# A change to a kernel

A Trainium2 kernel in raw Bass. Each change is traced through the code before it is run; then its result is given, and at the end why.

## The inputs

From the reference program:

~~~python
D_MODEL = 1024
BATCH = 1
SEQ = 512
DEPTH = 1
N_MEM = 256
POOL_WIDTH = D_MODEL
POOL_WINDOWS = (2, 4, 8, 16)
POOL_GROUPS = len(POOL_WINDOWS)
POOL_GROUP_DIM = POOL_WIDTH // POOL_GROUPS
LRU_WIDTH = D_MODEL
LRU_HEADS = 8
LRU_HEAD_DIM = LRU_WIDTH // LRU_HEADS
LRU_CONV = 4
LRU_C = 8.0
SCONV_WIDTH = D_MODEL
SCONV_K = 3
N_BRANCH = 3
SPLIT_POINTS = (POOL_WIDTH,
                POOL_WIDTH + LRU_WIDTH,
                POOL_WIDTH + LRU_WIDTH + SCONV_WIDTH,
                POOL_WIDTH + LRU_WIDTH + 2 * SCONV_WIDTH,
                POOL_WIDTH + LRU_WIDTH + 3 * SCONV_WIDTH)
IN_COLS = POOL_WIDTH + LRU_WIDTH + 3 * SCONV_WIDTH + N_BRANCH * D_MODEL
X_HEADS = 4
X_HEAD_DIM = D_MODEL // X_HEADS
D_FF = -(-8 * D_MODEL // (3 * 256)) * 256
ALPHA = (2 * DEPTH) ** 0.25
BETA = (8 * DEPTH) ** -0.25
LN_EPS = 1e-5
kernel_name = "hybrid_pool_rglru_shortconv_deepnorm"
~~~

The reference program's inputs, by name, type and shape:

~~~text
x: float32 [1, 512, 1024]
mem: float32 [1, 256, 1024]
w_in: float32 [1, 1024, 8192]
b_in: float32 [1, 8192]
pool_w: float32 [1, 4, 256, 256]
pool_scale: float32 [1, 1024]
lru_conv_w: float32 [1, 4, 1024]
lru_conv_b: float32 [1, 1024]
lru_w_r: float32 [1, 8, 128, 128]
lru_b_r: float32 [1, 1024]
lru_w_i: float32 [1, 8, 128, 128]
lru_b_i: float32 [1, 1024]
lru_lambda: float32 [1, 1024]
lru_w_out: float32 [1, 1024, 1024]
sconv_w: float32 [1, 3, 1024]
sconv_w_out: float32 [1, 1024, 1024]
w_mix_out: float32 [1, 1024, 1024]
xa_w_q: float32 [1, 1024, 1024]
xa_w_k: float32 [1, 1024, 1024]
xa_w_v: float32 [1, 1024, 1024]
xa_w_o: float32 [1, 1024, 1024]
ffn_w_gate: float32 [1, 1024, 2816]
ffn_w_up: float32 [1, 1024, 2816]
ffn_w_down: float32 [1, 2816, 1024]
ln_g: float32 [1, 3, 1024]
ln_b: float32 [1, 3, 1024]
~~~

## The kernel

This version passes the check below. Parts that the changes do not touch are left out, as marked.

~~~python
from contextlib import ExitStack
import concourse.bass as bass
from concourse import mybir
ALU = mybir.AluOpType
ACT = mybir.ActivationFunctionType
AX = mybir.AxisListType
F32 = mybir.dt.float32
F32R = mybir.dt.float32r
P = 128
SPLIT_SLOTS = 4
RAW_SLOTS = 2
LOOKAHEAD = SPLIT_SLOTS - 1
# ... lines 13 to 23 left out
    def __init__(self, sem, credit=0):
        self.sem, self.credit = sem, credit
    def done(self, n):
        return n + (1 + self.credit)
def hybrid_layer(nc, x, mem, w_in, b_in, pool_w, pool_scale, lru_conv_w, lru_conv_b, lru_w_r, lru_b_r,
                 lru_w_i, lru_b_i, lru_lambda, lru_w_out, sconv_w, sconv_w_out, w_mix_out, xa_w_q,
                 xa_w_k, xa_w_v, xa_w_o, ffn_w_gate, ffn_w_up, ffn_w_down, ln_g, ln_b, out):
    _, SEQ, D = x.shape
# ... lines 32 to 35 left out
    KT = D // P
# ... lines 37 to 47 left out
    A_BODY = len(A_ORDER)
    A_ITERS = GROUPS
    B_SET, B_SETS, B_OUTS = 7, 6, 8
    Y_SETS = (B_SETS, B_SETS + 1)
    Y_FIRST = B_SET * B_SETS + B_OUTS
    B_STEPS = Y_FIRST + 2 * B_SET
    F_FIRST, F_SET, F_SETS = 4, 7, (HT - 2) // 2
# ... lines 55 to 57 left out
    B0 = A0 + A_BODY * A_ITERS
# ... lines 59 to 63 left out
    G_FIRST, G_SET, G_SETS, G_GROUP = 8, 7, 2, 8
    G_PLAIN = HT - G_GROUP
    STEPS = G0 + G_PLAIN + G_SET * G_SETS
    with ExitStack() as ctx:
        def sb(name, shape, dt=F32, where=ctx):
            return where.enter_context(nc.sbuf_tensor(name, shape, dt))
        def signal(name, credit=0):
            return Signal(ctx.enter_context(nc.semaphore(name)), credit)
# ... lines 72 to 102 left out
        with ExitStack() as scope:
            sb("to_xb", [P, 48], F32, scope)
            xb = sb("xb", [P, 4, 4, 256], F32R, scope)
        act32 = sb("act32", [P, KT, SEQ])
        sb("past_xb", [P, 64])
        TILES = KT * SEQ
        with ExitStack() as scope:
# ... lines 110 to 128 left out
        with ExitStack() as scope:
# ... lines 130 to 132 left out
        with ExitStack() as scope:
            sb("to_rows", [P, 5 * TILES + 1024 + 3 * SEQ + 48], F32, scope)
            rows = sb("rows", [P, 2, P], F32, scope)
            tok1 = sb("tok1", [P, POOL_PAD], F32, scope)
        with ExitStack() as scope:
            sb("to_gates", [P, 2 * TILES], F32, scope)
            gates = sb("gates", [P, 2, KT, SEQ], F32, scope)
# ... lines 140 to 147 stand in the diff
            lru_l = sb("lru_l", [P, KT, SEQ], F32R, scope)
            cnv_l = sb("cnv_l", [P, KT, SEQ], F32R, scope)
        with ExitStack() as scope:
# ... lines 151 to 164 stand in the diff
            sb("to_memT", [P, T_AT + 16 - 4 * TILES - MT * D], F32, scope)
            memT_h = sb("memT_h", [P, KT, M], F32R, scope)
            memT_l = sb("memT_l", [P, KT, M], F32R, scope)
            pT_h = sb("pT_h", [P, MT, SEQ], F32R, scope)
            pT_l = sb("pT_l", [P, MT, SEQ], F32R, scope)
        with ExitStack() as scope:
# ... lines 171 to 175 left out
        with ExitStack() as scope:
# ... lines 177 to 191 left out
        with ExitStack() as scope:
# ... lines 193 to 197 left out
        ps = ctx.enter_context(nc.psum_tensor("ps", [P, 8, 512], F32))
        kept = nc.dram_tensor("kept", [2, KT - 2, P, SEQ], F32, kind="Internal").ap()
        x_in = [ctx.enter_context(nc.semaphore(f"x_in{t}")) for t in range(TT)]
        rows_in = ctx.enter_context(nc.semaphore("rows_in"))
        rows_in_act = ctx.enter_context(nc.semaphore("rows_in_act"))
        a_in = [ctx.enter_context(nc.semaphore(f"a_in{n}")) for n in range(8)]
        lru_kept = ctx.enter_context(nc.semaphore("lru_kept"))
        cnv_kept = ctx.enter_context(nc.semaphore("cnv_kept"))
        lru_back = ctx.enter_context(nc.semaphore("lru_back"))
        cnv_back = ctx.enter_context(nc.semaphore("cnv_back"))
        raw_in = [ctx.enter_context(nc.semaphore(f"raw_in{n}")) for n in range(RAW_SLOTS)]
        small_in = ctx.enter_context(nc.semaphore("small_in"))
        mem_in = ctx.enter_context(nc.semaphore("mem_in"))
        res_in = ctx.enter_context(nc.semaphore("res_in"))
        block_in = [ctx.enter_context(nc.semaphore(f"block_in{n}")) for n in range(6)]
        gate_in = [ctx.enter_context(nc.semaphore(f"gate_in{n}")) for n in range(6)]
        gb_in = ctx.enter_context(nc.semaphore("gb_in"))
        stored = ctx.enter_context(nc.semaphore("stored"))
        down_added = [ctx.enter_context(nc.semaphore(f"down_added{n}")) for n in range(3)]
        down_in = [ctx.enter_context(nc.semaphore(f"down_in{n}")) for n in range(8)]
        consts = signal("consts")
        ident_set = signal("ident_set")
        iv_done = signal("iv_done", 2)
        weights_used = signal("weights_used", SPLIT_SLOTS)
# ... lines 222 to 246 left out
        b_chain = signal("b_chain")
# ... lines 248 to 261 left out
        w_lo = signal("w_lo", SPLIT_SLOTS)
# ... lines 263 to 282 left out
        bs_sum = signal("bs_sum")
        bc_sum = signal("bc_sum")
        g0_used = signal("g0_used")
        br_lo = signal("br_lo")
        out_mul = signal("out_mul")
        out_add = signal("out_add")
# ... lines 289 to 319 left out
        FIRST = {"A": A0, "B": B0, "C": C0, "D": D0, "E": E0, "F": F0, "G": G0}
# ... lines 321 to 335 left out
        def w_at(phase, s):
            n = FIRST[phase] + s
            if 2 <= n < B0:
                return 48 if A_ORDER[n % A_BODY][:-1] in ("lru", "pool", "b") else 0
            if B0 + Y_FIRST <= n < C0:
# ... lines 341 to 348 left out
        def w_slot(w, phase, s, size=1024):
            at = w_at(phase, s)
            return w[:, ring(phase, s), at:at + size]
# ... lines 352 to 358 stand in the diff
        yt_of = (yt1f[:, 1], ytf[:, 1], ytf[:, 3], ytf[:, 5])
        def quarter(n):
            return raw[:, n // 2, n % 2 * 1024:(n % 2 + 1) * 1024].rearrange("p (k n) -> p k n", k=4)
        def a_step(i, name):
            return A_BODY * i + A_ORDER.index(name)
# ... lines 364 to 367 left out
        def as_at(i, n):
            return as_sum.done(4 * i + (1, 3, 2, 4).index(n))
# ... lines 370 to 372 left out
        def a_src(i, name):
            if name in ("pool_w", "ri"):
                half = ("pool_w", "ri").index(name)
                return raw[:, 1, 512 * half:512 * half + 512].rearrange("p (k n) -> p k n", k=2)
            return {"lru0": quarter(0), "lru1": quarter(1), "pool0": quarter(2), "pool1": quarter(3),
                    "b0": quarter(0), "b1": quarter(1), "P5": quarter(3), "P1": wx[:, W11], "P6": wx[:, W11],
# ... lines 379 to 383 left out
                return as_sum.sem, as_at(i, {"P5": 1, "P6": 2, "P7": 3, "P3": 4}[name])
# ... lines 385 to 396 left out
        A_POOL, A_CHAIN, A_D = 2, 4, 5
        def ri_bank(i, l, g):
            return A_POOL + g if l == 0 else m_bank(i) + 1 - g
# ... lines 400 to 410 stand in the diff
            return B_OUTS // 4 if s >= B_SETS else 0
        def b11_in(s):
            return gate_in[s % 2], 16 * (s // 2 + 1 + outs_between(s))
        def b21_in(s):
            return gate_in[2], 16 * (s + 1 + outs_between(s))
        def b12_in(s):
            return gate_in[3], 16 * (s + 1 + outs_between(s))
        def b22_in(s):
            return gate_in[4 + s % 2], 16 * (s // 2 + 1)
        def out_quarter(c):
            return c % 4 if c >= 4 else (0, 2, 1, 3)[c]
        def out_in(c):
            q = out_quarter(c)
            return gate_in[q], 16 * ((3, 3, 6, 6)[q] + c // 4 + 1)
        def b_step(s, product):
            if s == Y_SETS[0]:
                return Y_FIRST + "P1 P5 P6 P2 P7 - P4 P3".split().index(product)
            if s == Y_SETS[1]:
                return Y_FIRST + (5 if product == "P1" else 8 + "P6 P5 P7 P2 P4 P3".split().index(product))
            if product == "P1":
                return 0 if s == 0 else 1 + B_SET * (s - 1) + 4
            return 1 + B_SET * s + "P5 P6 P2 P7 P1 P4 P3".split().index(product)
        def out_step_no(c):
            return 1 + B_SET * (B_SETS - 1) + 4 if c == 0 else B_SET * B_SETS + c
        def b_used(s, product):
            return weights_used.done(B0 + b_step(s, product))
        def out_used(c):
            return weights_used.done(B0 + out_step_no(c))
        def bs_at(s, n):
            return bs_sum.done(4 * s + (1, 3, 2, 4).index(n))
        def bc_at(s, name):
# ... lines 442 to 448 stand in the diff
        def y_tiles(b, s, row, tok):
# ... lines 450 to 456 stand in the diff
            f = 4 * (s % 2) + 2 * row
            return gates[:, (1, 0, 1)[s // 2], f:f + 2, tok * 256:(tok + 1) * 256]
        def ba_bank(s):
            return (0, 3)[s % 2] if s < B_SETS else (6, 1)[s % 2]
        def bb_bank(s):
            return (1, 4)[s % 2] if s < B_SETS else (7, 2)[s % 2]
        def bd_bank(s):
            return (2, 5)[s % 2] if s < B_SETS else (0, 3)[s % 2]
# ... lines 465 to 472 left out
        def a11(s):
            return quarter(0)
        def a12(s):
            return quarter(1) if s % 2 == 0 else blocked(gb[:, 1, :])
        def a21(s):
            return quarter(2)
        def a22(s):
            return quarter(3) if s % 2 == 0 else blocked(gb[:, 0, :])
# ... lines 481 to 488 left out
        def f_step(s, product):
            if product == "P1":
                return F_FIRST if s == 0 else F_FIRST + 1 + F_SET * (s - 1) + 4
            order = "P2 P6 P5 P7 P1 P4 P3" if s < F_SETS - 1 else "P6 P5 P7 P2 P4 P3"
            return F_FIRST + 1 + F_SET * s + order.split().index(product)
# ... lines 494 to 497 left out
        def c_at(s, name):
            order = ("C11", "C22", "C12") if s < F_SETS - 1 else ("C22", "C11", "C12")
            return c_sum.done(3 * s + order.index(name))
        def silu_at(s, name):
            return silu_full.done(2 + 4 * (s // 2) + ("C11", "C22", "C21", "C12").index(name))
# ... lines 503 to 521 left out
        def gp_step(s, product):
            if product == "P1":
                return G_FIRST if s == 0 else G_FIRST + 1 + G_SET * (s - 1) + 4
            order = "P2 P6 P5 P7 P1 P4 P3" if s < G_SETS - 1 else "P6 P5 P7 P2 P4 P3"
# ... lines 526 to 530 left out
        def gc_at(s, name):
            order = ("C11", "C22", "C12") if s < G_SETS - 1 else ("C22", "C11", "C12")
# ... lines 533 to 555 left out
            return gw_sum.sem, gw_at(s, {"P5": 1, "P6": 2, "P7": 3, "P3": 4}[product])
# ... lines 557 to 593 left out
        def _(sp):
# ... lines 595 to 648 left out
                sp.wait_ge(w_lo.sem, a_low(i, "P5"))
                sp.wait_ge(as_sum.sem, as_at(i, 2))
                a_load(quarter(3), "pool", i + 1, 1, a_in[3])
                sp.wait_ge(w_lo.sem, a_low(i, "P7"))
# ... lines 653 to 659 left out
                sp.wait_ge(w_lo.sem, a_low(i, "P4"))
# ... lines 661 to 663 left out
                sp.wait_ge(w_lo.sem, a_low(i, "P3"))
# ... lines 665 to 668 left out
            def out_load(c):
                sp.dma_start(quarter(out_quarter(c)), cols(lru_w_out, c // 2 * COLS)[:, c % 2 * 4:c % 2 * 4 + 4, :]).then_inc(
                    out_in(c)[0], 16)
            def y_load(dst, s, row, half, sem):
                src = cols(sconv_w_out, (s - B_SETS) * 2 * COLS + row * COLS)[:, 4 * half:4 * half + 4, :]
                sp.dma_start(dst, src).then_inc(sem, 16)
            last = A_ITERS - 1
            sp.wait_ge(w_lo.sem, a_low(last, "P5"))
# ... lines 677 to 679 left out
            gate_load(b21(0), 0, 1, 0, b21_in(0)[0])
# ... lines 681 to 684 left out
            for s in range(1, B_SETS):
                sp.wait_ge(w_lo.sem, w_lo.done(B0 + b_step(s - 1, "P5")))
                sp.wait_ge(bs_sum.sem, bs_at(s - 1, 2))
                gate_load(b11(s), s, 0, 0, b11_in(s)[0])
                if s == 1:
                    sp.wait_ge(weights_used.sem, weights_used.done(B0 - 1))
                else:
                    sp.wait_ge(w_lo.sem, w_lo.done(B0 + b_step(s - 2, "P4")))
                gate_load(b22(s), s, 1, 1, b22_in(s)[0])
                sp.wait_ge(w_lo.sem, w_lo.done(B0 + b_step(s - 1, "P7")))
                gate_load(b21(s), s, 1, 0, b21_in(s)[0])
                sp.wait_ge(w_lo.sem, w_lo.done(B0 + b_step(s - 1, "P3")))
                gate_load(b12(s), s, 0, 1, b12_in(s)[0])
            sp.wait_ge(bs_sum.sem, bs_at(B_SETS - 1, 2))
            out_load(0)
            sp.wait_ge(w_lo.sem, w_lo.done(B0 + b_step(B_SETS - 1, "P7")))
            out_load(1)
            sp.wait_ge(bs_sum.sem, bs_at(B_SETS - 1, 4))
            out_load(2)
            sp.wait_ge(w_lo.sem, w_lo.done(B0 + b_step(B_SETS - 1, "P3")))
            out_load(3)
            for n in range(4, B_OUTS):
                before = [m for m in range(n) if out_quarter(m) == out_quarter(n)][-1]
                sp.wait_ge(w_lo.sem, w_lo.done(B0 + out_step_no(before)))
                out_load(n)
            s = Y_SETS[0]
            sp.wait_ge(w_lo.sem, w_lo.done(B0 + b_step(B_SETS - 2, "P4")))
            y_load(b22(s), s, 1, 1, b22_in(s)[0])
            sp.wait_ge(w_lo.sem, w_lo.done(B0 + out_step_no(4)))
            y_load(b11(s), s, 0, 0, b11_in(s)[0])
            sp.wait_ge(w_lo.sem, w_lo.done(B0 + out_step_no(6)))
            y_load(b21(s), s, 1, 0, b21_in(s)[0])
# ... lines 717 to 733 stand in the diff
                for n, w in enumerate((xa_w_k, xa_w_v, xa_w_q)):
                    load("D", 0, 3 * h + n, (col_slot(3 * h + n), cols(w, h * HD)))
            for n in range(KT // 2):
                load("E", 0, n, (row_slot(n), k_rows(xa_w_o, 2 * n)))
# ... lines 738 to 759 left out
                sp.wait_ge(w_lo.sem, w_lo.done(F0 + f_step(s - 2, "P4")))
# ... lines 761 to 766 left out
            sp.wait_ge(w_lo.sem, w_lo.done(F0 + f_step(F_SETS - 2, "P4")))
# ... lines 768 to 789 left out
            sp.wait_ge(w_lo.sem, w_lo.done(G0 + gp_step(1, "P7")))
# ... lines 791 to 800 left out
        def _(pool):
# ... lines 802 to 810 left out
            pool.wait_ge(weights_used.sem, a_used(A_ITERS - 1, "ri"))
            pool.dma_start(lru_f[:, 0:KT - 2, :], kept[0].rearrange("j p s -> p j s")).then_inc(lru_back, 16)
            pool.wait_ge(cnv_kept, 16 * (A_ITERS - 1))
# ... lines 814 to 820 stand in the diff
            pool.dma_start(xnat[:], x[0].rearrange("(t p) d -> p t d", p=P)).then_inc(res_in, 16)
            def load_gb(n):
                pool.dma_start(gb[:, 0, :], ln_g[0, n:n + 1, :].broadcast_to([P, D])).then_inc(gb_in, 16)
# ... lines 824 to 827 left out
            pool.wait_ge(w_lo.sem, w_lo.done(G0 + gp_step(0, "P7")))
            pool.wait_ge(w_lo.sem, w_lo.done(G0 + gp_step(0, "P4")))
            load_gb(2)
            def add_part(s, name, row, tok):
                pool.wait_ge(gc_sum.sem, gc_at(s, name))
                pool.dma_start(x_out(s, row, tok), two(kept_sums(s)[name]),
                               accum_op=ALU.add).then_inc(added(s, name)[0], 16)
            pool.wait_ge(plain_kept.sem, plain_kept.done(7))
            add_part(0, "C11", 0, 0)
            add_part(0, "C22", 1, 1)
            add_part(0, "C12", 0, 1)
            add_part(1, "C22", 1, 1)
            add_part(1, "C11", 0, 0)
            add_part(1, "C12", 0, 1)
        @block.tensor
        def _(pe):
# ... lines 844 to 995 left out
            def gate_1(s):
                if s >= 2:
                    pe.wait_ge(gate_full.sem, gate_at(s - 2, "C21"))
                product("B", b_step(s, "P1"), ba_bank(s), x_part(0, 0), True)
            def out_half(c):
# ... lines 1001 to 1005 left out
                if c == 2:
                    pe.wait_ge(bc_sum.sem, bc_at(B_SETS - 2, "C11"))
                    pe.wait_ge(gate_full.sem, gate_at(B_SETS - 2, "C21"))
                if c == 4:
                    pe.wait_ge(bc_sum.sem, bc_at(B_SETS - 2, "C12"))
                    pe.wait_ge(gate_full.sem, gate_at(B_SETS - 1, "C21"))
                if c == 6:
                    pe.wait_ge(bc_sum.sem, bc_at(B_SETS - 1, "C12"))
# ... lines 1014 to 1025 left out
            for s in range(B_SETS):
# ... lines 1027 to 1029 left out
                elif s >= 2:
                    pe.wait_ge(bc_sum.sem, bc_at(s - 2, "C12"))
                product("B", b_step(s, "P5"), bd_bank(s), BT1, True)
                pe.wait_ge(b_chain.sem, b_chain.done(3 * s))
                product("B", b_step(s, "P6"), ba_bank(s), BT2, False)
                if s >= 2:
                    pe.wait_ge(bc_sum.sem, bc_at(s - 2, "C11"))
                product("B", b_step(s, "P2"), bb_bank(s), x_part(1, 0), True)
                pe.wait_ge(b_chain.sem, b_chain.done(3 * s + 1))
# ... lines 1039 to 1043 left out
                pe.wait_ge(b_chain.sem, b_chain.done(3 * s + 2))
                product("B", b_step(s, "P4"), ba_bank(s), BT4, False)
                pe.wait_ge(bc_sum.sem, bc_at(s, "C22"))
# ... lines 1047 to 1051 left out
            pe.wait_ge(out_mul.sem, out_mul.done(1))
            product("B", b_step(s, "P1"), ba_bank(s), y_part(0, 0), True)
            pe.wait_ge(yt_lo.sem, yt_lo.done(0))
            pe.wait_ge(out_mul.sem, out_mul.done(3))
            product("B", b_step(s, "P5"), bd_bank(s), YT1, True)
            pe.wait_ge(yt_lo.sem, yt_lo.done(1))
            pe.wait_ge(b_chain.sem, b_chain.done(3 * s))
# ... lines 1059 to 1061 left out
            pe.wait_ge(b_chain.sem, b_chain.done(3 * s + 1))
# ... lines 1063 to 1065 left out
            pe.wait_ge(b_chain.sem, b_chain.done(3 * s + 2))
            product("B", b_step(s, "P4"), ba_bank(s), YT4, False)
            pe.wait_ge(bc_sum.sem, bc_at(s, "C22"))
            product("B", b_step(s, "P3"), bd_bank(s), y_part(1, 1), False)
            s = Y_SETS[1]
            pe.wait_ge(b_chain.sem, b_chain.done(3 * s))
            product("B", b_step(s, "P6"), ba_bank(s), YT2, False)
            pe.wait_ge(out_mul.sem, out_mul.done(5))
            product("B", b_step(s, "P5"), bd_bank(s), YT1, True)
            pe.wait_ge(b_chain.sem, b_chain.done(3 * s + 1))
            product("B", b_step(s, "P7"), ba_bank(s), YT3, False)
            product("B", b_step(s, "P2"), bb_bank(s), y_part(1, 0), True)
            pe.wait_ge(b_chain.sem, b_chain.done(3 * s + 2))
            product("B", b_step(s, "P4"), ba_bank(s), YT4, False)
            pe.wait_ge(bc_sum.sem, bc_at(s, "C22"))
            product("B", b_step(s, "P3"), bd_bank(s), y_part(1, 1), False)
            pe.wait_ge(mem_in, 16)
            pe.wait_ge(out_mul.sem, out_mul.done(y_at(Y_SETS[0], "C21")))
# ... lines 1084 to 1095 left out
            def k_ready(phase, it, s, stage):
                weights_ready(phase, it, g_step(s) if phase == "G" else s)
                pe.wait_ge(st_lo.sem, st_lo.done(stage))
# ... lines 1099 to 1127 left out
            for k in range(4):
                k_ready("C", 0, k, k)
                for t in range(TT):
                    if k == 0 and t == 0:
                        pe.wait_ge(bc_sum.sem, bc_at(Y_SETS[0], "C12"))
                        pe.wait_ge(out_mul.sem, out_mul.done(y_at(Y_SETS[1], "C21")))
                    if k == 0 and t == 1:
                        pe.wait_ge(bc_sum.sem, bc_at(Y_SETS[1], "C12"))
# ... lines 1136 to 1247 left out
            def product_1(s):
                if s >= 2:
                    if s % 2 == 0:
                        pe.wait_ge(silu_full.sem, silu_at(s - 2, "C21"))
# ... lines 1252 to 1254 left out
            def product_2(s):
                if s >= 2:
                    pe.wait_ge(c_sum.sem, c_at(s - 2, "C11"))
# ... lines 1258 to 1262 left out
            for s in range(F_SETS):
# ... lines 1264 to 1273 left out
                    pe.wait_ge(c_sum.sem, c_at(s - 2, "C12"))
# ... lines 1275 to 1287 left out
                pe.wait_ge(c_sum.sem, c_at(s, "C22"))
# ... lines 1289 to 1300 left out
            for t in (2, 0, 3, 1):
                if t == 0:
                    pe.wait_ge(c_sum.sem, c_at(F_SETS - 2, "C12"))
                    pe.wait_ge(silu_full.sem, silu_at(F_SETS - 2, "C21"))
# ... lines 1305 to 1326 left out
            for s in range(G_SETS):
# ... lines 1328 to 1350 left out
                pe.wait_ge(gc_sum.sem, gc_at(s, "C22"))
# ... lines 1352 to 1355 left out
            for t in (0, 3, 1, 2):
                if t == 0:
                    pe.wait_ge(gx_add.sem, gx_at(0, "C21"))
                if t == 3:
                    pe.wait_ge(plain_kept.sem, plain_kept.done(7))
                if t == 1:
                    pe.wait_ge(gc_sum.sem, gc_at(0, "C12"))
                    pe.wait_ge(gx_add.sem, gx_at(1, "C21"))
                if t == 2:
                    pe.wait_ge(gc_sum.sem, gc_at(1, "C12"))
# ... lines 1366 to 1372 left out
        def _(act):
# ... lines 1374 to 1398 left out
            def stage(source_ready, src, n, slot):
                source_ready()
                nc.scalar.activation(st_h[:, slot, :], src, ACT.Copy).then_inc(st_hi.sem, 1)
            def stage_c(k):
                stage(lambda: act.wait_ge(out_add.sem, out_add.done(y_at(Y_SETS[k // 4], "C12"))),
                      act32[:, k, :], k, k % SPLIT_SLOTS)
            def stage_e(k):
                stage(lambda: act.wait_ge(ot_full.sem, ot_full.done(k)), act32[:, k, :], k, k % SPLIT_SLOTS)
# ... lines 1407 to 1471 left out
            def gate_high(s, product):
# ... lines 1473 to 1479 left out
                elif product == "P5":
                    w_high("B", n, bs1(s), (bs_sum.sem, bs_at(s, 1)))
                elif product == "P6":
                    w_high("B", n, b11(s), (bs_sum.sem, bs_at(s, 2)))
                elif product == "P7":
                    w_high("B", n, b21(s), (bs_sum.sem, bs_at(s, 3)))
                else:
                    w_high("B", n, b12(s), (bs_sum.sem, bs_at(s, 4)))
# ... lines 1488 to 1595 left out
            def keep_b(s, product, dst):
                act.wait_ge(weights_used.sem, b_used(s, product))
                nc.scalar.activation(dst[:], ps[:, ba_bank(s), :], ACT.Copy).then_inc(b_chain.sem, 1)
# ... lines 1599 to 1603 left out
            def gate_of(s, name, row, tok):
                act.wait_ge(bc_sum.sem, bc_at(s, name))
                gate_sigmoid(s, row, tok, gate_c(s, row, tok))
            def gate_21(s):
                act.wait_ge(weights_used.sem, b_used(s, "P4"))
# ... lines 1609 to 1630 left out
            for s in range(B_SETS):
                final, nxt = s == B_SETS - 1, s + 1
# ... lines 1633 to 1638 left out
                if s:
                    act.wait_ge(bc_sum.sem, bc_at(s - 1, "C12"))
# ... lines 1641 to 1646 left out
                if s:
                    act.wait_ge(bc_sum.sem, bc_at(s - 1, "C22"))
# ... lines 1649 to 1654 left out
                else:
                    gate_high(nxt, "P5")
                    act.wait_ge(bc_sum.sem, bc_at(s, "C11"))
                    keep_b(nxt, "P1", bp1)
                    gate_high(nxt, "P6")
                gate_of(s, "C11", 0, 0)
# ... lines 1661 to 1665 left out
                gate_of(s, "C22", 1, 1)
# ... lines 1667 to 1669 left out
                    gate_high(nxt, "P7")
            gate_of(B_SETS - 1, "C12", 0, 1)
            def yt_high(n, dst):
                act.wait_ge(yt_sum.sem, yt_sum.done((0, 2, 1, 3)[n]))
# ... lines 1674 to 1679 stand in the diff
            out_high(5)
            yt_high(0, YT1)
            out_high(6)
# ... lines 1683 to 1686 left out
            s, t = Y_SETS
            for product in ("P1", "P5", "P6", "P2"):
                gate_high(s, product)
            keep_y(s, "P1", "C11")
# ... lines 1691 to 1695 left out
            keep_y(s, "P7", "C22")
            gate_high(t, "P6")
            keep_y(t, "P1", "C11")
# ... lines 1699 to 1704 left out
            keep_y(t, "P7", "C22")
            split("C", 0, -3)
            stage_c(0)
            stage_c(1)
# ... lines 1709 to 1715 stand in the diff
                split("C", 0, s)
                stage_c(s + LOOKAHEAD)
            deviation(0, 0, 0)
            deviation(0, 1, 2)
# ... lines 1720 to 1824 left out
            def silu_of(s, name, row, tok):
                act.wait_ge(c_sum.sem, c_at(s, name))
                nc.scalar.activation(gate_part(row, tok), gate_part(row, tok), ACT.Silu).then_inc(silu_full.sem, 1)
            def keep_q(s):
                if s:
                    act.wait_ge(c_sum.sem, c_at(s - 1, "C12"))
                keep_chain(s, "P6", q_sum, a_bank(s))
            def keep_r(s):
                if s:
                    act.wait_ge(c_sum.sem, c_at(s - 1, "C22"))
                keep_chain(s, "P7", r_sum, a_bank(s))
            for s in range(F_SETS - 1):
# ... lines 1837 to 1851 left out
                act.wait_ge(c_sum.sem, c_at(s, "C11"))
# ... lines 1853 to 1856 left out
                    act.wait_ge(weights_used.sem, f_used(s, "P4"))
# ... lines 1858 to 1873 left out
            act.wait_ge(w_lo.sem, w_lo.done(F0 + f_step(final, "P3")))
# ... lines 1875 to 1886 left out
            def gx_high(name):
                if name[0] == "T":
                    act.wait_ge(gx_sum.sem, gx_sum.done(("T1", "T3", "T2", "T4").index(name)))
# ... lines 1890 to 1926 left out
            act.wait_ge(*added(0, "C22"))
# ... lines 1928 to 1933 left out
        def _(dve):
# ... lines 1935 to 1952 left out
            def stage(src, n, slot):
                dve.wait_ge(st_hi.sem, st_hi.done(n))
                nc.vector.tensor_tensor(st_l[:, slot, :], src, st_h[:, slot, :].bitcast(F32),
                                        ALU.subtract).then_inc(st_lo.sem, 1)
            def layer_norm(n, t, bank, meanwhile=None):
# ... lines 1958 to 1965 left out
                if n == 2 and t == 0:
                    dve.wait_ge(gx_add.sem, gx_at(G_SETS - 1, "C21"))
# ... lines 1968 to 2113 left out
            def a_sum_1(i):
# ... lines 2115 to 2117 left out
                nc.vector.tensor_tensor(quarter(3), wx[:, W21], wx[:, W22], ALU.add).then_inc(as_sum.sem, 1)
# ... lines 2119 to 2122 left out
            def a_sum_2(i):
                dve.wait_ge(as_sum.sem, as_at(i, 3))
                dve.wait_ge(w_lo.sem, a_low(i, "P1"))
                nc.vector.tensor_tensor(wx[:, W11], quarter(3), wx[:, W11], ALU.subtract).then_inc(as_sum.sem, 1)
# ... lines 2127 to 2145 left out
                dve.wait_ge(weights_used.sem, a_used(i, "P4"))
# ... lines 2147 to 2153 left out
                dve.wait_ge(weights_used.sem, a_used(i, "P3"))
# ... lines 2155 to 2182 left out
            def gate_low(s, product):
                w_low("B", b_step(s, product), {"P1": b11, "P6": b11, "P5": bs1, "P2": b12, "P3": b12, "P7": b21,
                                                "P4": b22}[product](s))
# ... lines 2186 to 2192 stand in the diff
                    dve.wait_ge(w_lo.sem, w_lo.done(B0 + b_step(s - 1, "P6")))
                else:
                    dve.wait_ge(w_lo.sem, a_low(A_ITERS - 1, "b1"))
                dve.wait_ge(*b21_in(s))
                dve.wait_ge(*b22_in(s))
                nc.vector.tensor_tensor(bs1(s), b21(s), b22(s), ALU.add).then_inc(bs_sum.sem, 1)
            def gate_sum_3(s):
                dve.wait_ge(bs_sum.sem, bs_at(s, 1))
                dve.wait_ge(*b11_in(s))
                nc.vector.tensor_tensor(b21(s), b11(s), b21(s), ALU.subtract).then_inc(bs_sum.sem, 1)
            def gate_sum_2(s):
                dve.wait_ge(bs_sum.sem, bs_at(s, 3))
                dve.wait_ge(w_lo.sem, w_lo.done(B0 + b_step(s, "P1")))
                nc.vector.tensor_tensor(b11(s), bs1(s), b11(s), ALU.subtract).then_inc(bs_sum.sem, 1)
            def gate_sum_4(s):
                dve.wait_ge(bs_sum.sem, bs_at(s, 2))
                dve.wait_ge(w_lo.sem, w_lo.done(B0 + b_step(s, "P2")))
                nc.vector.tensor_tensor(b12(s), b12(s), b11(s), ALU.subtract).then_inc(bs_sum.sem, 1)
# ... lines 2211 to 2318 left out
            def gate_11(s):
# ... lines 2320 to 2325 left out
                dve.wait_ge(weights_used.sem, b_used(s, "P2"))
                dve.wait_ge(b_chain.sem, b_chain.done(3 * s))
                nc.vector.tensor_tensor(gate_c(s, 0, 0), two(ps[:, bb_bank(s), :]), two(bp1[:]),
                                        ALU.add).then_inc(bc_sum.sem, 1)
            def gate_22(s):
                dve.wait_ge(weights_used.sem, b_used(s, "P5"))
                dve.wait_ge(b_chain.sem, b_chain.done(3 * s + 2))
                nc.vector.tensor_tensor(gate_c(s, 1, 1), two(ps[:, bd_bank(s), :]), two(br[:]),
                                        ALU.add).then_inc(bc_sum.sem, 1)
            def gate_12(s):
                dve.wait_ge(weights_used.sem, b_used(s, "P3"))
                dve.wait_ge(b_chain.sem, b_chain.done(3 * s + 1))
                nc.vector.tensor_tensor(gate_c(s, 0, 1), two(ps[:, bd_bank(s), :]), two(bq[:]),
                                        ALU.add).then_inc(bc_sum.sem, 1)
            def use_g0(s, name, row, tok):
# ... lines 2341 to 2343 left out
                nc.vector.tensor_tensor(y, y, gate_c(s, row, tok), ALU.mult).then_inc(g0_used.sem, 1)
            def merge(u):
                branch = u // 4
                dve.wait_ge(weights_used.sem, out_used(2 * u + 1))
                for l in range(2):
                    g = gates[:, branch, 2 * (u % 4) + l, :]
                    nc.vector.tensor_tensor(g, g, ps[:, out_banks(u)[l], :], ALU.mult).then_inc(out_mul.sem, 1)
                for l in range(2):
                    f = 2 * (u % 4) + l
                    dve.wait_ge(out_mul.sem, out_mul.done(2 * u + l))
                    nc.vector.tensor_tensor(act32[:, f, :], act32[:, f, :], gates[:, branch, f, :],
                                            ALU.add).then_inc(out_add.sem, 1)
# ... lines 2356 to 2360 left out
            for s in range(B_SETS):
# ... lines 2362 to 2380 left out
                else:
# ... lines 2382 to 2391 left out
                    elif s == 2:
                        use_g0(0, "C11", 0, 0)
                        use_g0(0, "C21", 1, 0)
                    elif s == 3:
                        use_g0(0, "C12", 0, 1)
                        use_g0(1, "C11", 0, 0)
                    gate_low(nxt, "P2")
                    if s == 2:
                        use_g0(0, "C22", 1, 1)
                    elif s == 3:
                        use_g0(1, "C21", 1, 0)
                    elif s == 4:
                        use_g0(1, "C22", 1, 1)
# ... lines 2405 to 2412 left out
            def y_block(row, tok):
                return cnv_f[:, 4 * row:4 * row + 4, tok * 256:(tok + 1) * 256]
            def yt_sums():
                dve.wait_ge(cnv_back, 16)
                dve.wait_ge(out_step.sem, out_step.done(KT - 1))
                dve.wait_ge(weights_used.sem, b_used(B_SETS - 1, "P3"))
# ... lines 2419 to 2428 left out
            def y_sum(s, name, bank):
                kept_ = y_kept(s, name)
                nc.vector.tensor_tensor(kept_, ps[:, bank, :], kept_, ALU.add).then_inc(bc_sum.sem, 1)
            def y_gated(s, name, row, tok):
                g, kept_ = y_tiles(gates[:, 1], s, row, tok), y_kept(s, name)
                dve.wait_ge(bc_sum.sem, bc_at(s, name))
                nc.vector.tensor_tensor(g, g, two(kept_), ALU.mult).then_inc(out_mul.sem, 1)
            def y_add(s, name, row, tok):
                y = y_tiles(act32, s, row, tok)
                dve.wait_ge(out_mul.sem, out_mul.done(y_at(s, name)))
                nc.vector.tensor_tensor(y, y, y_tiles(gates[:, 1], s, row, tok), ALU.add).then_inc(out_add.sem, 1)
            def y_11(s):
# ... lines 2441 to 2465 stand in the diff
            dve.wait_ge(yt_sum.sem, yt_sum.done(3))
            for n in range(KT // 2):
                branch_low(1, n)
# ... lines 2469 to 2476 left out
            gate_sum_1(s)
            gate_sum_3(s)
            gate_low(s, "P1")
            gate_sum_2(s)
# ... lines 2481 to 2519 stand in the diff
                stage(act32[:, k, :], k, k % SPLIT_SLOTS)
            layer_norm(0, 0, 0)
            layer_norm(0, 1, 2)
# ... lines 2523 to 2549 left out
            def weighed(h):
                for d in range(2):
                    dve.wait_ge(pv_full.sem, pv_full.done(2 * h + d))
                    nc.vector.tensor_copy(act32[:, 2 * h + d, :], ps[:, d, :]).then_inc(ot_full.sem, 1)
# ... lines 2554 to 2627 left out
            def gated_free(s, name):
                if s == 0:
                    dve.wait_ge(h_full.sem, h_full.done(1))
                elif s % 2 == 0:
                    dve.wait_ge(h_full.sem, h_full.done(2 + 4 * (s // 2 - 1) + ("C11", "C22", "C21", "C12").index(name)))
# ... lines 2633 to 2640 left out
                dve.wait_ge(weights_used.sem, f_used(s, "P5"))
# ... lines 2642 to 2646 left out
                dve.wait_ge(weights_used.sem, f_used(s, "P3"))
# ... lines 2648 to 2650 left out
            def h_of(s, name, row, tok):
# ... lines 2652 to 2654 left out
                nc.vector.tensor_tensor(part, part, gate_part(row, tok), ALU.mult).then_inc(h_full.sem, 1)
            def h_21(s):
                dve.wait_ge(weights_used.sem, f_used(s, "P4"))
                dve.wait_ge(silu_full.sem, silu_at(s - 1, "C21"))
# ... lines 2659 to 2732 left out
            def gx_low(name):
                h_, l_ = gx_form(name)
                dve.wait_ge(gx_hi.sem, gx_hi.done(GX.index(name)))
# ... lines 2736 to 2783 left out
            def down_c(s, name, product, bank):
                dve.wait_ge(weights_used.sem, gp_used(s, product))
                dve.wait_ge(g_chain.sem, g_chain.done(3 * s + ("C11", "C12", "C22").index(name)))
# ... lines 2787 to 2796 left out
                dve.wait_ge(weights_used.sem, gp_used(s, "P4"))
# ... lines 2798 to 2870 left out
~~~

## The check

Each version is built for the chip and then run in the instruction-level simulator with its race detector on. The run must end, and the outputs must be finite and agree with the reference within bounds. A version can fail by a data race, a semaphore race, a deadlock, NaN or inf, wrong values, a read of memory that it has not written, or a refusal by the build. The simulator fills memory that was never written with NaN and refuses most reads of bytes that still belong to an earlier tile.

## Change 1, to the kernel above

~~~diff
--- before.py
+++ after.py
@@ -140,8 +140,10 @@
             sb("to_x0", [P, 8], F32, scope)
             x0 = sb("x0", [P, 4, 256], F32, scope)
             bp1, bq, br = (sb(name, [P, SEQ], F32, scope) for name in ("bp1", "bq", "br"))
-            sb("to_ta", [P, 40], F32, scope)
-            ta = sb("ta", [P, 4, 4, 256], F32R, scope)
+            sb("to_t1", [P, 56], F32, scope)
+            t1 = sb("t1", [P, 2, 4, 256], F32R, scope)
+            sb("to_t2", [P, 48], F32, scope)
+            t2 = sb("t2", [P, 2, 4, 256], F32R, scope)
             tb = sb("tb", [P, 4, 4, 256], F32R, scope)
         T_AT = 4 * TILES + 1024 + 3 * SEQ + 48
         with ExitStack() as scope:
@@ -151,14 +153,19 @@
             sb("to_lru_h", [P, T_AT + 16], F32, scope)
             lru_h = sb("lru_h", [P, KT, SEQ], F32R, scope)
             cnv_h = sb("cnv_h", [P, KT, SEQ], F32R, scope)
+            sb("to_par", [P, 64], F32, scope)
             par = sb("par", [P, DECAY_EXP + 1, KT], F32, scope)
             corr = sb("corr", [P, GROUPS, POOL_PAD], F32, scope)
             inv_win = sb("inv_win", [P, GROUPS], F32, scope)
             soft = sb("soft", [P, 8, KT], F32, scope)
         with ExitStack() as scope:
             sb("to_y", [P, T_AT + 16], F32, scope)
-            y22 = sb("y22", [P, 4, 256], F32, scope)
-            y_p1, y_q, y_r = (sb(name, [P, 2, SEQ], F32, scope) for name in ("y_p1", "y_q", "y_r"))
+            y22, y12 = (sb(name, [P, 4, 256], F32, scope) for name in ("y22", "y12"))
+            y_r = sb("y_r", [P, 2, SEQ], F32, scope)
+        with ExitStack() as scope:
+            ys1 = sb("ys1", [P, 4, 256], F32, scope)
+            sb("to_y21", [P, 4 * TILES + 8], F32, scope)
+            y21 = sb("y21", [P, 4, 256], F32, scope)
         with ExitStack() as scope:
             sb("to_mem", [P, 4 * TILES], F32, scope)
             mem_nat = sb("mem_nat", [P, MT, D], F32, scope)
@@ -352,7 +359,7 @@
         def x_part(row, tok):
             return tuple(b[:, 4 * row:4 * row + 4, tok * 256:(tok + 1) * 256] for b in (xT_h, xT_l))
         TF11, TF21, TF12, TF22 = range(4)
-        BT1, BT2 = (ta[:, 0], ta[:, 1]), (ta[:, 2], ta[:, 3])
+        BT1, BT2 = (t1[:, 0], t1[:, 1]), (t2[:, 0], t2[:, 1])
         BT3, BT4 = (tb[:, 0], tb[:, 1]), (tb[:, 2], tb[:, 3])
         YT1, YT2 = (yt1[:, 0], yt1[:, 1]), (yt[:, 0], yt[:, 1])
         YT3, YT4 = (yt[:, 2], yt[:, 3]), (yt[:, 4], yt[:, 5])
@@ -400,11 +407,11 @@
         def b11(s):
             return quarter(s % 2)
         def bs1(s):
-            return quarter(1 - s % 2)
+            return quarter(1 - s % 2) if s < Y_SETS[1] else ys1[:]
         def b21(s):
-            return quarter(2)
+            return quarter(2) if s < Y_SETS[1] else y21[:]
         def b12(s):
-            return quarter(3)
+            return quarter(3) if s < Y_SETS[1] else y12[:]
         def b22(s):
             return x0[:] if s % 2 == 0 else xq[:, 0:4, 256:512] if s < B_SETS else y22[:]
         def outs_between(s):
@@ -442,7 +449,7 @@
             order = ("C11", "C22", "C12") if s < Y_SETS[1] else ("C22", "C11", "C12")
             return bc_sum.done(3 * s + order.index(name))
         def y_at(s, name):
-            order = ("C11", "C22", "C21", "C12") if s < Y_SETS[1] else ("C22", "C11", "C21", "C12")
+            order = ("C11", "C22", "C21", "C12") if s < Y_SETS[1] else ("C22", "C21", "C11", "C12")
             return KT + 4 * (s - B_SETS) + order.index(name)
         def y_part(row, tok):
             return tuple(b[:, 4 * row:4 * row + 4, tok * 256:(tok + 1) * 256] for b in (cnv_h, cnv_l))
@@ -450,7 +457,9 @@
             f = 4 * (s - B_SETS) + 2 * row
             return b[:, f:f + 2, tok * 256:(tok + 1) * 256]
         def y_kept(s, name):
-            return {"C11": y_p1, "C12": y_q, "C22": y_r}[name][:, s - B_SETS, :]
+            if name == "C22":
+                return y_r[:, s - B_SETS, :]
+            return gates[:, 0, KT // 2 + 2 * (s - B_SETS) + ("C11", "C12").index(name), :]
         def gate_at(s, name):
             return gate_full.done(8 * s + 2 * ("C11", "C21", "C22", "C12").index(name) + 1)
         def gate_c(s, row, tok):
@@ -717,17 +726,16 @@
             sp.wait_ge(w_lo.sem, w_lo.done(B0 + out_step_no(7)))
             y_load(b12(s), s, 0, 1, b12_in(s)[0])
             s = Y_SETS[1]
+            sp.wait_ge(bc_sum.sem, bc_at(B_SETS - 1, "C12"))
+            y_load(b21(s), s, 1, 0, b21_in(s)[0])
             sp.wait_ge(w_lo.sem, w_lo.done(B0 + b_step(s - 1, "P5")))
             sp.wait_ge(bs_sum.sem, bs_at(s - 1, 2))
             y_load(b11(s), s, 0, 0, b11_in(s)[0])
-            sp.wait_ge(weights_used.sem, out_used(B_OUTS - 1))
+            sp.wait_ge(weights_used.sem, out_used(B_OUTS - 2))
             y_load(b22(s), s, 1, 1, b22_in(s)[0])
-            sp.wait_ge(w_lo.sem, w_lo.done(B0 + b_step(s - 1, "P7")))
-            y_load(b21(s), s, 1, 0, b21_in(s)[0])
-            sp.wait_ge(w_lo.sem, w_lo.done(B0 + b_step(s - 1, "P3")))
             y_load(b12(s), s, 0, 1, b12_in(s)[0])
             sp.wait_ge(bs_sum.sem, bs_at(s, 4))
-            sp.wait_ge(w_lo.sem, w_lo.done(B0 + b_step(s, "P5")))
+            sp.wait_ge(w_lo.sem, w_lo.done(B0 + b_step(s, "P6")))
             for n in range(KT // 2):
                 load("C", 0, n, (row_slot(n), k_rows(w_mix_out, 2 * n)))
             for h in range(HEADS):
@@ -814,7 +822,7 @@
             pool.wait_ge(w_lo.sem, a_low(A_ITERS - 1, "P3"))
             pool.dma_start(cnv_f[:, 0:KT - 2, :], kept[1].rearrange("j p s -> p j s")).then_inc(cnv_back, 16)
             pool.wait_ge(bc_sum.sem, bc_at(B_SETS - 1, "C12"))
-            pool.wait_ge(w_lo.sem, w_lo.done(B0 + b_step(Y_SETS[0], "P4")))
+            pool.wait_ge(w_lo.sem, w_lo.done(B0 + b_step(Y_SETS[1], "P7")))
             pool.dma_start(mem_nat[:], mem[0].rearrange("(t p) d -> p t d", p=P)).then_inc(mem_in, 16)
             pool.wait_ge(weights_used.sem, weights_used.done(C0 - 1))
             pool.wait_ge(out_add.sem, out_add.done(KT - 1))
@@ -1674,6 +1682,7 @@
                 nc.scalar.activation(dst[0], yt_of[n], ACT.Copy).then_inc(yt_hi.sem, 1)
             def keep_y(s, product, name):
                 act.wait_ge(weights_used.sem, b_used(s, product))
+                act.wait_ge(out_add.sem, out_add.done((5, 7)[s - B_SETS]))
                 nc.scalar.activation(y_kept(s, name), ps[:, ba_bank(s), :], ACT.Copy).then_inc(b_chain.sem, 1)
             for n in range(KT // 2):
                 branch_high(1, n)
@@ -1709,7 +1718,7 @@
             split("C", 0, -2)
             stage_c(2)
             split("C", 0, -1)
-            act.wait_ge(out_mul.sem, out_mul.done(y_at(Y_SETS[1], "C12")))
+            act.wait_ge(out_mul.sem, out_mul.done(y_at(Y_SETS[1], "C22")))
             for t in range(MT):
                 turned(8 + 2 * t, t, 4 + 2 * t, memT_h, P)
             for s in range(5):
@@ -2186,7 +2195,9 @@
             def out_low(c):
                 w_low("B", out_step_no(c), quarter(out_quarter(c)))
             def gate_sum_1(s):
-                if s == Y_SETS[0]:
+                if s == Y_SETS[1]:
+                    dve.wait_ge(weights_used.sem, out_used(B_OUTS - 2))
+                elif s == Y_SETS[0]:
                     dve.wait_ge(w_lo.sem, w_lo.done(B0 + out_step_no(5)))
                 elif s:
                     dve.wait_ge(bs_sum.sem, bs_at(s - 1, 4))
@@ -2441,25 +2452,23 @@
                 dve.wait_ge(weights_used.sem, b_used(s, "P2"))
                 dve.wait_ge(b_chain.sem, b_chain.done(3 * s))
                 y_sum(s, "C11", bb_bank(s))
-                y_gated(s, "C11", 0, 0)
-                y_add(s, "C11", 0, 0)
             def y_22(s):
                 dve.wait_ge(weights_used.sem, b_used(s, "P5"))
                 dve.wait_ge(b_chain.sem, b_chain.done(3 * s + 2))
                 y_sum(s, "C22", bd_bank(s))
-                y_gated(s, "C22", 1, 1)
-                y_add(s, "C22", 1, 1)
+            def y_12(s):
+                dve.wait_ge(weights_used.sem, b_used(s, "P3"))
+                dve.wait_ge(b_chain.sem, b_chain.done(3 * s + 1))
+                y_sum(s, "C12", bd_bank(s))
             def y_21(s):
                 g = y_tiles(gates[:, 1], s, 1, 0)
                 dve.wait_ge(weights_used.sem, b_used(s, "P4"))
                 nc.vector.tensor_tensor(g, g, two(ps[:, ba_bank(s), :]), ALU.mult).then_inc(out_mul.sem, 1)
                 y_add(s, "C21", 1, 0)
-            def y_12(s):
-                dve.wait_ge(weights_used.sem, b_used(s, "P3"))
-                dve.wait_ge(b_chain.sem, b_chain.done(3 * s + 1))
-                y_sum(s, "C12", bd_bank(s))
-                y_gated(s, "C12", 0, 1)
-                y_add(s, "C12", 0, 1)
+            def y_into(s, name):
+                row, tok = {"C11": (0, 0), "C22": (1, 1), "C12": (0, 1)}[name]
+                y_gated(s, name, row, tok)
+                y_add(s, name, row, tok)
             s, t = Y_SETS
             yt_sums()
             out_low(5)
@@ -2481,39 +2490,46 @@
             gate_low(s, "P5")
             merge(2)
             gate_low(s, "P6")
+            gate_sum_1(t)
+            gate_sum_3(t)
             gate_low(s, "P2")
             gate_sum_4(s)
             merge(3)
             gate_low(s, "P7")
             gate_low(t, "P1")
-            gate_sum_1(t)
-            gate_sum_3(t)
+            gate_sum_2(t)
             gate_low(s, "P4")
-            gate_sum_2(t)
+            y_11(s)
             gate_low(s, "P3")
-            y_11(s)
+            y_22(s)
+            y_into(s, "C11")
             gate_low(t, "P6")
-            y_22(s)
+            y_into(s, "C22")
             gate_low(t, "P5")
+            y_21(s)
             gate_low(t, "P7")
-            y_21(s)
             gate_low(t, "P2")
             gate_sum_4(t)
             y_12(s)
+            y_into(s, "C12")
             gate_low(t, "P4")
             gate_low(t, "P3")
             y_22(t)
             split("C", 0, -3)
             stage(act32[:, 0, :], 0, 0)
+            stage(act32[:, 1, :], 1, 1)
             y_11(t)
-            stage(act32[:, 1, :], 1, 1)
+            y_into(t, "C22")
+            y_21(t)
             split("C", 0, -2)
-            y_21(t)
+            y_12(t)
             stage(act32[:, 2, :], 2, 2)
             split("C", 0, -1)
-            y_12(t)
             for t in range(MT):
                 turned(8 + 2 * t, t, 4 + 2 * t, memT_h, memT_l)
+            t = Y_SETS[1]
+            y_into(t, "C11")
+            y_into(t, "C12")
             for s in range(5):
                 split("C", 0, s)
                 k = s + LOOKAHEAD
~~~

### Trace

1. Hunks in order.
 - `ta` becomes `t1` and `t2` with pads of 56 and 48 words; `tb` moves. `par`, `corr`, `inv_win` and `soft` move by 64 words.
 - `y12`, `ys1` and `y21` are new; `y_p1` and `y_q` go.
 - `BT1`/`BT2` now point into `t1` and `t2`. For set 7, `bs1`, `b21` and `b12` leave the quarters.
 - `y_at` gets the order C22, C21, C11, C12 for set 7. `y_kept` puts C11/C12 in `gates[:, 0, 4..7]`.
 - SP loads set 7's b21 first, under a wait on `bc_sum`; b22 and b12 wait on out 6; the wait before C changes from P5 to P6.
 - `mem_nat` waits for Y1 P7. `keep_y` gains an `out_add` wait. ACT's wait before `turned` becomes C22.
 - `gate_sum_1` gets a set 7 branch. `y_11`, `y_22`, `y_12` are split from a new `y_into`.
 - DVE's order changes: set 7's sums 1 and 3 move up before `gate_low(s, "P2")` and `gate_sum_4(s)`.

2. Addresses, in words after the region's base. TILES = 4096 and T_AT = 16384+1024+1536+48 = 18992. `gates` is 8192..16384, `x0` 16392..17416, `bp1` 17416..17928, `bq` ..18440, `br` ..18952. With 56 words of pad, `t1` is 19008..21056; then `t2` 21104..23152 and `tb` 23152..27248. `lru_h` is 19008..23104 and `cnv_h` ..27200, so `par` starts at 27264, above `tb`'s end. That move closes.

3. Are `y22` (19008..20032) and `y12` (20032..21056) free when out 6 is done? They cover `lru_h[0:4]`. `out_load(c)` takes the k half `c % 2`, so out 6 is the last user of tiles 0..3, and out 7 uses tiles 4..7. `ys1` at 0..1024 lies in `lru_l[0:2]`, also finished with out 6. `sp.wait_ge(weights_used.sem, out_used(B_OUTS - 2))` and the same wait in `gate_sum_1` close both.

4. `y21` starts at 1024+16384+8 = 17416 and covers `bp1` and `bq` exactly. Their last reader is `gate_12(5)`; `sp.wait_ge(bc_sum.sem, bc_at(B_SETS - 1, "C12"))` precedes the load. `mem_nat` (16384..18432) covers it later, after `w_lo` of Y1 P7, the last product that takes b21. Closed.

5. `y_kept` in `gates[:, 0, 4..7]`: set 6 uses tiles 4 and 5, read by `merge(2)`, whose last `out_add` index is 5. Set 7 uses 6 and 7, `merge(3)`, last index 7. `act.wait_ge(out_add.sem, out_add.done((5, 7)[s - B_SETS]))` matches. The `xnat` DMA waits only for `out_add.done(KT - 1)` and `weights_used.done(C0 - 1)`, and set 7's C11/C12 are read after that. Where `xnat` lies is in lines left out, so this stays undecided.

6. Do the counters behind `y_at` and `bc_at` match DVE's issue? `out_mul` for set 6 goes C11, C22, C21, C12, and for set 7 C22, C21, C11, C12. Both agree with the new lists. `bc_sum` goes C11, C22, C12 and then C22, C11, C12, also as coded.

7. The third counter is `bs_sum`. Its index is `bs_sum.done(4 * s + (1, 3, 2, 4).index(n))`, with `done(n) = n + 1` because its credit is 0. This line is unchanged. It requires that each set's four sums are issued 1, 3, 2, 4, and that all four of one set come before any of the next.
 - Sets 0..5 give 24 increments.
 - Set 6: `gate_sum_1(s)` makes 25, `gate_sum_3(s)` 26, `gate_sum_2(s)` 27.
 - The fourth sum of set 6 should make 28.

8. The new DVE order after that is `gate_low(s, "P5")`, `merge(2)`, `gate_low(s, "P6")`, `gate_sum_1(t)`, `gate_sum_3(t)`, `gate_low(s, "P2")`, `gate_sum_4(s)`. With t = 7, `gate_sum_1(t)` has no `bs_sum` wait in its new branch. It waits for out 6 and the two loads, adds, and brings `bs_sum` to 28.

9. Then `gate_sum_3(t)` starts with `dve.wait_ge(bs_sum.sem, bs_at(s, 1))`: `4*7 + 0 = 28`, `done(28) = 29`. The semaphore is at 28. Can anything else supply the 29th increment? Every printed `bs_sum` increment is in the four `gate_sum_*` functions on `nc.vector`. `gate_sum_4(s)`, which would supply it, is behind this wait in the same DVE stream. The Trainium skill's overview gives each engine its own instruction stream and program counter, so later DVE work cannot pass the wait.

10. Did the old order meet the same wait? There `gate_sum_4(s)` made 28 before `gate_sum_1(t)` made 29, so the wait passed. The hunk moves the sums of t ahead of it and leaves the numbering alone. Could a left-out line supply a spare increment? `gate_sum_2(s)` stands right before the region, and the old code's waits of exact value, such as `bs_at(s, 4)` on SP, fit 4 per set.

11. Is DVE sure to reach this point? `gate_sum_1(t)` needs y21, loaded after the `bc_sum` wait that set 5 satisfies, and y22. SP reaches y22 after `bs_at(6, 2) = 27`, already met, and after `w_lo` of Y0 P5, which DVE issued earlier. Out 6 needs nothing from later DVE work. So the loads arrive and DVE stops at the 29.

12. What follows: PE waits for low parts of P2 of set 6, ACT for `bs_at(6, 4)` and later sums, SP for `bs_at(7, 4) = 32`, and Pool for `w_lo` of Y1 P7. None of these raises `bs_sum`. The premature 28 could also satisfy `bs_at(6, 4)` before the b12 difference exists, but that user comes behind P7's high part, which needs only 26, and then needs weight slots that DVE no longer produces. The possible `xnat` overlap needs `weights_used` at C0-1, which is never reached.

13. Forecast: the address moves and the other two counters hold. The `bs_sum` order does not: DVE waits for 29 at a count of 28 on every schedule, with the next increment behind the wait. The run is expected to stop in a deadlock before any later hazard can matter.

Verdict before the run: it deadlocks (chance of passing: 3 in 100).

### Result

The version failed with a semaphore race.

~~~text
SemaphoreRace: DVE (I-10422) waits for semaphore $131 gate_in2 >= 144, which can be met by SP (I-238) (incremented it to 144) and also by SP (I-242) (incremented it to 160): on hardware the wait may pass after either.
~~~

## Trying a fix

DVE waits for gate_in2 >= 144, which is b21_in(6): 16 * (6 + 1 + 2). SP (I-238) loads set 6's b21; SP (I-242) loads set 7's and brings 160. The change moved that second load ahead of the waits tied to set 6, leaving only set 5's bc_sum, so 160 is ordered after neither DVE's wait nor the load it counts. The b12 pair repeats the slip on gate_in[3], with 144 and 160: its w_lo wait on P3 was removed. SP must see each set 6 load landed before issuing set 7's; waiting there keeps the new buffers and early places. Step 9's bs_sum stop is also real: gate_sum_3(t) needs 29 at 28. Sums 1 and 3 of t must follow gate_sum_4(s).

~~~diff
--- before.py
+++ after.py
@@ -728,4 +728,5 @@
             s = Y_SETS[1]
             sp.wait_ge(bc_sum.sem, bc_at(B_SETS - 1, "C12"))
+            sp.wait_ge(*b21_in(Y_SETS[0]))
             y_load(b21(s), s, 1, 0, b21_in(s)[0])
             sp.wait_ge(w_lo.sem, w_lo.done(B0 + b_step(s - 1, "P5")))
@@ -734,4 +735,5 @@
             sp.wait_ge(weights_used.sem, out_used(B_OUTS - 2))
             y_load(b22(s), s, 1, 1, b22_in(s)[0])
+            sp.wait_ge(*b12_in(Y_SETS[0]))
             y_load(b12(s), s, 0, 1, b12_in(s)[0])
             sp.wait_ge(bs_sum.sem, bs_at(s, 4))
@@ -2491,8 +2493,8 @@
             merge(2)
             gate_low(s, "P6")
+            gate_low(s, "P2")
+            gate_sum_4(s)
             gate_sum_1(t)
             gate_sum_3(t)
-            gate_low(s, "P2")
-            gate_sum_4(s)
             merge(3)
             gate_low(s, "P7")
~~~

Each 160 now follows the 144 that SP has waited for, and both awaited loads stand earlier in SP's stream, so no cycle forms. The bs_sum order becomes 28 for set 6's fourth sum, then 29 to 32 for set 7, matching bs_at. No space total changes. The main risk is a hazard hidden until now: xnat may overlap the kept sums in gates[:, 0, 4..7], since its place is left out. A pass is more likely than not. Chance of passing: 72 in 100.

The patched version passed the check.

The pass bears out the patch as a whole (not run on a chip). It cures the b21 race; the b12 wait and the `bs_sum` move were not tested alone, and b12's consumer wait is in left-out lines. "leaving only set 5's bc_sum" is false: `w_lo` waits for outs 6 and 7 also precede. Neither "must" holds: separate semaphores or a renumbered `bs_at` would do. The overlap of the paired loads is given up. So is the place of set 7's sums 1 and 3 before `gate_low(s, "P2")`, though they still stand ahead of `merge(3)`, earlier than before the change.

## Why change 1 failed

The rule comes from the message: an increment that a `>=` wait does not count, but that could meet it in a counted one's place, has to be ordered after that wait, or after the increments that it counts. Before the change, SP's `w_lo` wait for P7 of set 6 held back set 7's b21, and the one for P3 held back b12. The new address `y21` separates the bytes, not the counts.

A chip could be harmed. The Trainium skill's DMA page says the up to 16 engines of a DMA finish independently and that two DMAs sharing a semaphore can fill each other's count, so `quarter(2)` could be read before it has fully landed.

The trace in hindsight. Step 11 stopped short at a true sentence: "`gate_sum_1(t)` needs y21, loaded after the `bc_sum` wait that set 5 satisfies". It looked at whether the load arrives, never at which semaphore it raises. Step 4 likewise closed the early load by addresses alone, and step 6 recounted only `out_mul` and `bc_sum`. Evaluating the printed `b21_in` for sets 6 and 7 beside the removed P7 wait would have shown the shared semaphore.

Steps 7 to 9 hold by the code: the stop they found is in the failing version, though no run reported it, and the patched version reorders the sums. Step 12 is wrong to list ACT as waiting for `bs_at(6, 4)`: that value is 28, which `gate_sum_1(7)` already reaches, as the same step says further on. Step 13's ranking is false: a hazard ahead of the deadlock was reported first. The `xnat` doubt of step 5 concerns lines that the patch leaves alone, and the patched version passed.

To carry over. When a DMA load is issued earlier or given a new buffer, check every wait for a lower count of its completion semaphore: the new increment has to be ordered after that wait, or after the increments that the wait counts. A removed wait may have protected the count as well as the bytes.
